# S5 mixer: the cross-block output term of each channel chunk, and the PE/ACT handshakes around it

A Trainium2 kernel in raw Bass, reviewed for correctness before it was run.

## The reference

~~~python
import math
import jax, jax.numpy as jnp
from jax import lax
import numpy as np
D_MODEL = 1024
BATCH = 1
SEQ = 256
DEPTH = 4
N_MIXERS = 3
Q_BLOCK = 128
RMS_EPS = 1e-6
SB_HEADS = 16
SB_HEAD_DIM = D_MODEL // SB_HEADS
S5_GROUP = 16
S5_GROUPS = D_MODEL // S5_GROUP
S5_STATE = 64
S5_DT_MIN = 1e-3
S5_DT_MAX = 1e-1
MLA_HEADS = 16
MLA_NOPE = 64
MLA_ROPE = 32
MLA_V = 64
MLA_Q_RANK = 384
MLA_KV_RANK = 256
ROPE_THETA = 10000.0
D_FF = 2816
N_EXPERTS = 8
TOP_K = 2
D_FF_EXPERT = 1408
N_SB = (DEPTH + 2) // 3
N_S5 = (DEPTH + 1) // 3
N_MLA = DEPTH // 3
N_DENSE = (DEPTH + 1) // 2
N_MOE = DEPTH // 2
kernel_name = 'hybrid_stickbreak_s5_mla_moe_trunk'
def rms_norm(x, g):
    xf = x.astype(jnp.float32)
    y = xf * lax.rsqrt(jnp.mean(xf * xf, axis=-1, keepdims=True) + RMS_EPS)
    return (y * g.astype(jnp.float32)).astype(x.dtype)
def stick_breaking_attention(h, w_qkv, w_o):
    b, l, _ = h.shape
    qkv = (h @ w_qkv).reshape(b, l, 3, SB_HEADS, SB_HEAD_DIM)
    q, k, v = qkv[:, :, 0], qkv[:, :, 1], qkv[:, :, 2]
    scale = SB_HEAD_DIM ** -0.5
    outs = []
    for start in range(0, l, Q_BLOCK):
        end = start + Q_BLOCK
        z = jnp.einsum('bqhd,bkhd->bhqk', q[:, start:end], k[:, :end]).astype(jnp.float32) * scale
        strict = jnp.arange(end)[None, :] < jnp.arange(start, end)[:, None]
        log_one_minus = jnp.where(strict, jax.nn.log_sigmoid(-z), 0.0)
        tail = lax.cumsum(log_one_minus, axis=3, reverse=True) - log_one_minus
        weights = jnp.where(strict, jnp.exp(jax.nn.log_sigmoid(z) + tail), 0.0)
        outs.append(jnp.einsum('bhqk,bkhd->bqhd', weights.astype(v.dtype), v[:, :end]))
    o = jnp.concatenate(outs, axis=1).reshape(b, l, SB_HEADS * SB_HEAD_DIM)
    return o @ w_o
def _complex_affine_combine(prev, nxt):
    a1r, a1i, b1r, b1i = prev
    a2r, a2i, b2r, b2i = nxt
    ar = a2r * a1r - a2i * a1i
    ai = a2r * a1i + a2i * a1r
    br = a2r * b1r - a2i * b1i + b2r
    bi = a2r * b1i + a2i * b1r + b2i
    return (ar, ai, br, bi)
def s5_layer(h, lam_re, lam_im, log_dt, b_re, b_im, c_re, c_im, d_skip, w_glu):
    f32 = jnp.float32
    bsz, l, _ = h.shape
    lam_re = lam_re.astype(f32)
    lam_im = lam_im.astype(f32)
    dt = jnp.exp(log_dt.astype(f32))[:, None]
    mag = jnp.exp(lam_re * dt)
    ang = lam_im * dt
    a_re, a_im = mag * jnp.cos(ang), mag * jnp.sin(ang)
    den = lam_re * lam_re + lam_im * lam_im
    num_re = a_re - 1.0
    f_re = (num_re * lam_re + a_im * lam_im) / den
    f_im = (a_im * lam_re - num_re * lam_im) / den
    b_re = b_re.astype(f32)
    b_im = b_im.astype(f32)
    bb_re = f_re[..., None] * b_re - f_im[..., None] * b_im
    bb_im = f_re[..., None] * b_im + f_im[..., None] * b_re
    u = h.reshape(bsz, l, S5_GROUPS, S5_GROUP).astype(f32)
    bu_re = jnp.einsum('blgc,gpc->lbgp', u, bb_re)
    bu_im = jnp.einsum('blgc,gpc->lbgp', u, bb_im)
    a_re_t = jnp.broadcast_to(a_re, (l, 1) + a_re.shape)
    a_im_t = jnp.broadcast_to(a_im, (l, 1) + a_im.shape)
    _, _, x_re, x_im = lax.associative_scan(_complex_affine_combine, (a_re_t, a_im_t, bu_re, bu_im), axis=0)
    y = (jnp.einsum('lbgp,gcp->blgc', x_re, c_re.astype(f32))
         - jnp.einsum('lbgp,gcp->blgc', x_im, c_im.astype(f32)))
    y = y.reshape(bsz, l, D_MODEL) + d_skip.astype(f32) * h.astype(f32)
    y = jax.nn.gelu(y).astype(h.dtype)
    val, gate = jnp.split(y @ w_glu, 2, axis=-1)
    return val * jax.nn.sigmoid(gate)
def apply_rope(t, cos, sin):
    half = t.shape[-1] // 2
    t1 = t[..., :half].astype(jnp.float32)
    t2 = t[..., half:].astype(jnp.float32)
    return jnp.concatenate([t1 * cos - t2 * sin, t1 * sin + t2 * cos], axis=-1).astype(t.dtype)
def mla_attention(h, w_in, q_norm, w_q_b, kv_norm, w_kv_b, w_o, cos, sin):
    b, l, _ = h.shape
    c = h @ w_in
    q_c = c[..., :MLA_Q_RANK]
    kv_c = c[..., MLA_Q_RANK:MLA_Q_RANK + MLA_KV_RANK]
    k_rope = apply_rope(c[..., MLA_Q_RANK + MLA_KV_RANK:], cos, sin)
    q = (rms_norm(q_c, q_norm) @ w_q_b).reshape(b, l, MLA_HEADS, MLA_NOPE + MLA_ROPE)
    q_nope = q[..., :MLA_NOPE]
    q_rope = apply_rope(q[..., MLA_NOPE:], cos[:, None, :], sin[:, None, :])
    kv = (rms_norm(kv_c, kv_norm) @ w_kv_b).reshape(b, l, MLA_HEADS, MLA_NOPE + MLA_V)
    k_nope, v = kv[..., :MLA_NOPE], kv[..., MLA_NOPE:]
    scale = (MLA_NOPE + MLA_ROPE) ** -0.5
    outs = []
    for start in range(0, l, Q_BLOCK):
        end = start + Q_BLOCK
        s = (jnp.einsum('bqhd,bkhd->bhqk', q_nope[:, start:end], k_nope[:, :end])
             + jnp.einsum('bqhr,bkr->bhqk', q_rope[:, start:end], k_rope[:, :end])).astype(jnp.float32) * scale
        causal = jnp.arange(end)[None, :] <= jnp.arange(start, end)[:, None]
        p = jax.nn.softmax(jnp.where(causal, s, -jnp.inf), axis=-1)
        outs.append(jnp.einsum('bhqk,bkhv->bqhv', p.astype(v.dtype), v[:, :end]))
    o = jnp.concatenate(outs, axis=1).reshape(b, l, MLA_HEADS * MLA_V)
    return o @ w_o
def swiglu(h, w_gate_up, w_down):
    g, u = jnp.split(h @ w_gate_up, 2, axis=-1)
    return (jax.nn.silu(g) * u) @ w_down
def moe_swiglu(h, w_router, b_router, w_gate_up, w_down):
    b, l, d = h.shape
    hf = h.reshape(b * l, d)
    logits = (hf @ w_router).astype(jnp.float32) + b_router.astype(jnp.float32)
    top_v, top_i = lax.top_k(logits, TOP_K)
    top_w = jax.nn.softmax(top_v, axis=-1)
    gates = jnp.sum(jax.nn.one_hot(top_i, N_EXPERTS, dtype=jnp.float32) * top_w[..., None], axis=1)
    out = jnp.zeros((b * l, d), jnp.float32)
    for e in range(N_EXPERTS):
        out = out + gates[:, e:e + 1] * swiglu(hf, w_gate_up[e], w_down[e]).astype(jnp.float32)
    return out.astype(h.dtype).reshape(b, l, d)
def setup_inputs(seed: int = 0) -> dict:
    key = jax.random.key(seed)
    ks = iter(jax.random.split(key, 32))
    f32 = jnp.float32
    def nrm(shape, scale):
        return jax.random.normal(next(ks), shape, f32) * scale
    def gain(shape):
        return 1.0 + 0.05 * jax.random.normal(next(ks), shape, f32)
    state_idx = jnp.arange(S5_STATE, dtype=f32)
    return {
        'x': nrm((BATCH, SEQ, D_MODEL), 1.0),
        'norm_mix': gain((DEPTH, D_MODEL)),
        'norm_ffn': gain((DEPTH, D_MODEL)),
        'final_norm': gain((D_MODEL,)),
        'sb_w_qkv': nrm((N_SB, D_MODEL, 3 * D_MODEL), D_MODEL ** -0.5),
        'sb_w_o': nrm((N_SB, D_MODEL, D_MODEL), D_MODEL ** -0.5),
        's5_lambda_re': -0.5 + 0.01 * jax.random.normal(next(ks), (N_S5, S5_GROUPS, S5_STATE), f32),
        's5_lambda_im': math.pi * state_idx + 0.01 * jax.random.normal(next(ks), (N_S5, S5_GROUPS, S5_STATE), f32),
        's5_log_dt': jax.random.uniform(next(ks), (N_S5, S5_GROUPS), f32, math.log(S5_DT_MIN), math.log(S5_DT_MAX)),
        's5_b_re': nrm((N_S5, S5_GROUPS, S5_STATE, S5_GROUP), (2 * S5_GROUP) ** -0.5),
        's5_b_im': nrm((N_S5, S5_GROUPS, S5_STATE, S5_GROUP), (2 * S5_GROUP) ** -0.5),
        's5_c_re': nrm((N_S5, S5_GROUPS, S5_GROUP, S5_STATE), S5_STATE ** -0.5),
        's5_c_im': nrm((N_S5, S5_GROUPS, S5_GROUP, S5_STATE), S5_STATE ** -0.5),
        's5_d': nrm((N_S5, D_MODEL), 1.0),
        's5_w_glu': nrm((N_S5, D_MODEL, 2 * D_MODEL), D_MODEL ** -0.5),
        'mla_w_in': nrm((N_MLA, D_MODEL, MLA_Q_RANK + MLA_KV_RANK + MLA_ROPE), D_MODEL ** -0.5),
        'mla_q_norm': gain((N_MLA, MLA_Q_RANK)),
        'mla_w_q_b': nrm((N_MLA, MLA_Q_RANK, MLA_HEADS * (MLA_NOPE + MLA_ROPE)), MLA_Q_RANK ** -0.5),
        'mla_kv_norm': gain((N_MLA, MLA_KV_RANK)),
        'mla_w_kv_b': nrm((N_MLA, MLA_KV_RANK, MLA_HEADS * (MLA_NOPE + MLA_V)), MLA_KV_RANK ** -0.5),
        'mla_w_o': nrm((N_MLA, MLA_HEADS * MLA_V, D_MODEL), (MLA_HEADS * MLA_V) ** -0.5),
        'ffn_w_gate_up': nrm((N_DENSE, D_MODEL, 2 * D_FF), D_MODEL ** -0.5),
        'ffn_w_down': nrm((N_DENSE, D_FF, D_MODEL), D_FF ** -0.5),
        'moe_w_router': nrm((N_MOE, D_MODEL, N_EXPERTS), D_MODEL ** -0.5),
        'moe_b_router': nrm((N_MOE, N_EXPERTS), 0.01),
        'moe_w_gate_up': nrm((N_MOE, N_EXPERTS, D_MODEL, 2 * D_FF_EXPERT), D_MODEL ** -0.5),
        'moe_w_down': nrm((N_MOE, N_EXPERTS, D_FF_EXPERT, D_MODEL), D_FF_EXPERT ** -0.5),
    }
def reference(x, norm_mix, norm_ffn, final_norm, sb_w_qkv, sb_w_o,
              s5_lambda_re, s5_lambda_im, s5_log_dt, s5_b_re, s5_b_im, s5_c_re, s5_c_im, s5_d, s5_w_glu,
              mla_w_in, mla_q_norm, mla_w_q_b, mla_kv_norm, mla_w_kv_b, mla_w_o,
              ffn_w_gate_up, ffn_w_down, moe_w_router, moe_b_router, moe_w_gate_up, moe_w_down):
    l = x.shape[1]
    pos = jnp.arange(l, dtype=jnp.float32)
    inv_freq = ROPE_THETA ** (-jnp.arange(0, MLA_ROPE, 2, dtype=jnp.float32) / MLA_ROPE)
    ang = pos[:, None] * inv_freq[None, :]
    cos, sin = jnp.cos(ang), jnp.sin(ang)
    for i in range(DEPTH):
        h = rms_norm(x, norm_mix[i])
        kind, slot = i % N_MIXERS, i // N_MIXERS
        if kind == 0:
            m = stick_breaking_attention(h, sb_w_qkv[slot], sb_w_o[slot])
        elif kind == 1:
            m = s5_layer(h, s5_lambda_re[slot], s5_lambda_im[slot], s5_log_dt[slot], s5_b_re[slot], s5_b_im[slot],
                         s5_c_re[slot], s5_c_im[slot], s5_d[slot], s5_w_glu[slot])
        else:
            m = mla_attention(h, mla_w_in[slot], mla_q_norm[slot], mla_w_q_b[slot], mla_kv_norm[slot],
                              mla_w_kv_b[slot], mla_w_o[slot], cos, sin)
        x = x + m.astype(x.dtype)
        h = rms_norm(x, norm_ffn[i])
        if i % 2 == 0:
            f = swiglu(h, ffn_w_gate_up[i // 2], ffn_w_down[i // 2])
        else:
            f = moe_swiglu(h, moe_w_router[i // 2], moe_b_router[i // 2], moe_w_gate_up[i // 2], moe_w_down[i // 2])
        x = x + f.astype(x.dtype)
    return rms_norm(x, final_norm)
_drawn_inputs = setup_inputs
def setup_inputs(seed=0):
    import zlib
    import numpy as np
    out = dict(_drawn_inputs(seed))
    spreads = {}
    factors = {'s5_lambda_re': 8.0, 'mla_q_norm': 3.749}
    for name, (base, spread) in spreads.items():
        noise = np.random.default_rng([zlib.crc32(name.encode()), seed]).standard_normal(out[name].shape)
        drawn = base * np.exp(spread * noise) if base else spread * noise
        out[name] = __import__('jax').numpy.asarray(drawn.astype(out[name].dtype))
    for name, factor in factors.items():
        out[name] = (out[name] * factor).astype(out[name].dtype)
    return out
~~~

## The kernel before

This version passed the check below.

Parts that the change does not touch are left out, as marked.

~~~python
from contextlib import ExitStack
import numpy as np
import concourse.bass as bass
from concourse import mybir
F32 = mybir.dt.float32
F32R = mybir.dt.float32r
U32 = mybir.dt.uint32
I32 = mybir.dt.int32
ALU = mybir.AluOpType
ACT = mybir.ActivationFunctionType
AX = mybir.AxisListType
P = 128
D = 1024
L = 256
TT = L // P
KC = D // P
EPS = 1e-6
HEADS, HD = 16, 64
PAIRS = HEADS // 2
NOPE, ROPE, MV = 64, 32, 64
QR, KVR = 384, 256
QH = NOPE + ROPE
MLA_SCALE = float(QH) ** -0.5
ST = 32
SG, SS = 16, 64
FF, FE, NE = 2816, 1408, 8
W = 384
SLOT = KC * W
RAW, SPL = 4, 3
NEG = -1.0e30
CAP = P
C_ID, C_POW, C_TRI, C_ONE, C_CAUSAL, C_IOTA, C_LOWER, C_ONES, C_COS, C_SIN = (
    0, 128, 132, 260, 388, 516, 772, 900, 1028, 1060)
C_FIRST = 132
C_END = 1092
TWO_PI = 2.0 * np.pi
PI_A = 6.28125
PI_B = float(np.float32(np.round((TWO_PI - PI_A) * 2 ** 22) / 2 ** 22))
PI_C = float(TWO_PI - PI_A - PI_B)
PI_MAX = 3.1415925
# ... lines 41 to 87 left out
def weight_pieces():
# ... lines 89 to 103 left out
    DCOLS = widths(D)
# ... lines 105 to 142 left out
def hybrid_trunk(nc, consts, gain_cols, w_all, x_in, norm_mix, norm_ffn, final_norm, lam_re_in, lam_im_in,
# ... lines 144 to 146 left out
    DCOLS = widths(D)
    GU_D, GU_E = widths(FF), widths(FE)
    MOE_PIECES = 3 * len(GU_E)
    assert MOE_PIECES % RAW == 0 and MOE_PIECES % SPL == 0
    NP = len(pieces)
    with ExitStack() as ctx:
        def sb(name, shape, dt=F32):
            return ctx.enter_context(nc.sbuf_tensor(name, shape, dt))
        sems = {}
        def sem(name):
            sems[name] = ctx.enter_context(nc.semaphore(name))
            return sems[name]
        PS = ctx.enter_context(nc.psum_tensor("PS", [P, 8, 512], F32))
# ... lines 160 to 180 left out
        def stage(*tensors):
            made = {}
            with ExitStack() as scope:
                for name, shape, dt in tensors:
                    made[name] = scope.enter_context(nc.sbuf_tensor(name, shape, dt))
            return made
        H = ("h", [P, TT, D], F32)
# ... lines 188 to 191 left out
        KB = 256
# ... lines 193 to 237 left out
        tabs = nc.dram_tensor("s5_tables", [KC, P, SLOT], F32, kind="Internal").ap()
        y_mem = nc.dram_tensor("expert_rows", [(NE - 1) * P, D], F32, kind="Internal").ap()
        afd = nc.dram_tensor("s5_rows_af", [ST, 8, P], F32, kind="Internal").ap()
# ... lines 241 to 254 left out
        CHAIN_V = [0]
# ... lines 256 to 273 left out
        def load_piece(sp, p0, de=0):
            if TAB0 <= p0 < base["moe0"]:
                sp.wait_ge(s5_o, p0 + 1 - TAB0 + KC - RAW)
            elif p0 >= RAW:
                sp.wait_ge(lo_done, p0 - RAW + 1 + MOE_PIECES * de)
# ... lines 279 to 282 left out
        def split_hi(act, p0, de=0):
# ... lines 284 to 288 left out
            if p0 >= SPL:
                act.wait_ge(w_used, p0 - SPL + 1 + MOE_PIECES * de)
            act.activation(whi[p0 % SPL][:, 0:n], raw[p0 % RAW][:, 0:n], ACT.Copy).then_inc(hi_done, 1)
        def split_lo(dve, p0, de=0):
            if p0 >= NP:
# ... lines 294 to 298 left out
        FIRST = psize(0) // 2
        def split_first_hi(act):
            act.wait_ge(raw_in[0], 16)
            act.activation(whi[0][:, 0:FIRST], raw[0][:, 0:FIRST], ACT.Copy).then_inc(first_hi, 1)
            act.activation(whi[0][:, FIRST:2 * FIRST], raw[0][:, FIRST:2 * FIRST], ACT.Copy).then_inc(hi_done, 1)
        def split_first_lo(dve):
            dve.wait_ge(first_hi, 1)
# ... lines 306 to 318 left out
        def sp_program(sp):
# ... lines 320 to 345 left out
            for p0 in range(base["s5"] + RAW - 1, base["moe0"]):
                load_piece(sp, p0)
            sp.wait_ge(s5_o, KC)
            moe_loads(sp, 0)
            for p0 in range(base["mla"], base["moe1"]):
# ... lines 351 to 366 left out
        STAGES = ["sb0", "dense0", "s5", "moe0", "mla", "dense1", "sb1", "moe1"]
        def held_back(n, count):
            return range(base[STAGES[n]] + SPL - count, base[STAGES[n]] + SPL) if 1 <= n < 8 else ()
        WHOLE = {2: 0, 3: 1, 7: 2, 8: 3}
        TURNS = [8, 8, 4, 4, 8, 8, 8, 4]
        TP0 = [sum(TURNS[:n]) for n in range(8)]
        LO0 = [TP0[n] - (4 if n > 2 else 0) for n in range(8)]
        AFTER_PROJ = ((6, 0), (7, 0), (2, 0), (3, 0), (4, 0), (5, 0), (6, 1), (7, 1))
        CHUNK_AT = {0: ((0, 0), (1, 0), (2, 0), (3, 0), (7, 0), (4, 0), (5, 0), (6, 0)),
# ... lines 376 to 383 left out
        def turn_x(pe, n, ks):
            for k in ks:
# ... lines 386 to 388 left out
                for t in range(TT):
                    i = pe.transpose(PS[:, bank, half * L + t * P:half * L + (t + 1) * P],
                                     x[:, t, k * P:(k + 1) * P], ident)
                i.then_inc(nrm_tp, 1)
        def rows_sq(act, n):
# ... lines 394 to 397 left out
        def norm_act(act, n):
            if n not in WHOLE:
                if n == 0:
                    act.wait_ge(cols_in, 16)
                for k in range(KC):
                    act.wait_ge(nrm_tp, TP0[n] + k + 1)
                    act.activation(hT_hi[:, k, :], chunk(n, k), ACT.Copy, scale=gain_of(n, k)).then_inc(nrm_hi, 1)
                if n == 0:
                    split_first_hi(act)
# ... lines 407 to 417 left out
            if n in (3, 7):
                act.wait_ge(m_wr, 32 * (n // 4 + 1))
                act.activation(mo["wrh"][:], mo["wr"][:], ACT.Copy).then_inc(m_hi, 1)
            for j in range(4):
                act.wait_ge(nrm_tp, TP0[n] + j + 1)
                if n == 2:
                    act.activation(s5m["hTf"][:, 2 * j:2 * j + 2, :].rearrange("p k l -> p (k l)"), PS[:, j, :],
                                   ACT.Copy).then_inc(nrm_hi, 1)
                else:
                    act.activation(hT_hi[:, 2 * j:2 * j + 2, :].rearrange("p k l -> p (k l)"), PS[:, j, :],
                                   ACT.Copy).then_inc(nrm_hi, 1)
        def mean_sq(dve, n):
            for t in range(TT):
# ... lines 431 to 433 left out
        def norm_dve(dve, n):
            if n not in WHOLE:
# ... lines 436 to 443 left out
                if n in (0, 6):
                    for t in range(TT):
                        dve.wait_ge(nrm_rs, TT * n + t + 1)
                        dve.tensor_scalar(RS_DIAG[:, t, :], ident, stat[:, 2, t:t + 1], None, ALU.mult)\
                            .then_inc(rs_diag, 1)
                for p0 in held_back(n, 2):
# ... lines 450 to 485 left out
        def keep_warm(pe, bank, count):
            for _ in range(count):
                pe.matmul(PS[:, bank, :], ident, cst[:, C_IOTA:C_IOTA + 512], start=True, stop=True,
                          skip_group_check=True)
        WARM_BANK = (None, 7, 0, 4, 0, 7, 0, 7, None)
        def norm_pe(pe, n):
            if n == 0:
                pe.wait_ge(cst_in, 16)
                for t in range(TT):
                    pe.wait_ge(x_in_s[t], 16)
                    for k in range(KC):
                        bank = CHUNK_AT[0][k][0]
                        i = pe.transpose(PS[:, bank, t * P:(t + 1) * P], x[:, t, k * P:(k + 1) * P], ident)
                        if t == TT - 1:
                            i.then_inc(nrm_tp, 1)
# ... lines 501 to 507 left out
            if n == 3:
                pe.wait_ge(s5_pr, 2)
            keep_warm(pe, WARM_BANK[n], 4)
            for t in range(TT):
                pe.wait_ge(nrm_h, TT * WHOLE[n] + t + 1)
                for k in range(KC):
                    o = (k % 2) * L + t * P
                    i = pe.transpose(PS[:, k // 2, o:o + P], h[:, t, k * P:(k + 1) * P], ident)
                    if t == TT - 1 and k % 2:
                        i.then_inc(nrm_tp, 1)
# ... lines 518 to 555 left out
        NB = D // P
        QT, KT, VV = att["qT"], att["kT"], att["vv"]
        AZ, SP_, PW = [att["az0"], att["az1"]], [att["sp0"], att["sp1"]], [att["pw0"], att["pw1"]]
        QKB = ((4, 5, 6), (7, 2, 3))
        QKW = [w // P for _, w in DCOLS]
# ... lines 561 to 564 left out
        RS_DIAG, RS_ROW = att["az0"][:, :, 0:P], gain[:, 0:L]
# ... lines 566 to 686 left out
        def sb_act(act, a, n):
# ... lines 688 to 693 left out
            for i, (c0, w) in enumerate(DCOLS):
                act.wait_ge(w_used, b0 + 6 + i + 1)
                split_hi(act, b0 + 6 + i + SPL)
                act.activation(VV[:, 0, c0:c0 + w], PS[:, (2 * i) % 4, 0:w], ACT.Copy, scale=stat[:, 2, 0:1])\
                    .then_inc(at_va, 1)
            if a == 0:
                s5_par_act(act)
            act.preload_act_table_set("natural_log_exp_and_others")
            for i in range(PAIRS + 2):
# ... lines 703 to 716 left out
                if i >= 2:
                    k = i - 2
                    act.wait_ge(at_pv, PAIRS * a + k + 1)
                    act.activation(hT_hi[:, k, :], PS[:, 6 + k % 2, 0:L], ACT.Copy).then_inc(at_oh, 1)
            proj_act(act, b0 + 9)
        def sb_dve(dve, a, n):
# ... lines 723 to 782 left out
        JD = len(GU_D)
        AHI, ALO = [ff["ahi0"], ff["ahi1"]], [ff["alo0"], ff["alo1"]]
        def numbered(n):
            return {key: s for s, key in enumerate(ffn_order(n))}
        ND, NX = numbered(JD), numbered(len(GU_E))
        def turn_at(j):
            return (4 if j == 1 else 2) * 512
        def dense_pe(pe, f, n):
# ... lines 791 to 823 left out
            for j in range(JD + 2):
# ... lines 825 to 830 left out
                if 1 <= j <= JD:
                    pe.wait_ge(f_mul, JD * f + j)
                    for c in range(GU_D[j - 1][1] // P):
                        for t in range(TT):
                            o = turn_at(j) + c * L + t * P
                            last = pe.transpose(psf[:, o:o + P], ff["act"][:, t, c * P:(c + 1) * P], ident)
                    last.then_inc(f_tp, 1)
                if j == JD:
# ... lines 839 to 860 left out
        def dense_act(act, f, n):
            b0 = base[f"dense{f}"]
            for j in range(JD + 2):
# ... lines 864 to 874 left out
                if 1 <= j <= JD:
                    m = GU_D[j - 1][1] // P * L
                    act.wait_ge(f_tp, JD * f + j)
                    act.activation(AHI[(j - 1) % 2][:, 0:m], psf[:, turn_at(j):turn_at(j) + m], ACT.Copy)\
                        .then_inc(f_hi, 1)
                if 2 <= j < JD:
# ... lines 881 to 902 left out
                p, w = b0 + ND["u", j], GU_D[j][1]
                dve.wait_ge(w_used, p + 1)
                dve.wait_ge(f_silu, JD * f + j + 1)
                for t in range(TT):
                    i = dve.scalar_tensor_tensor(out=ff["act"][:, t, 0:w], in0=PS[:, 2 + t, 0:w],
                                                 scalar=stat[:, 2, t:t + 1], in1=ff["sg"][:, t, 0:w],
                                                 op0=ALU.mult, op1=ALU.mult)
                i.then_inc(f_mul, 1)
                if j < JD - 1:
                    split_lo(dve, p + SPL)
            low_part(JD - 1)
            split_lo(dve, b0 + ND["u", JD - 1] + SPL)
            if f == 0:
                s5_taps_dve(dve, JD - 1)
            for half in range(2):
                c = slice(half * 512, half * 512 + 512)
                for t in range(TT):
                    if (half, t) == (1, TT - 1):
                        dve.wait_ge(w_used, b0 + 3 * JD)
                    else:
                        dve.wait_ge(f_down, 3 * f + 2 * half + t + 1)
                    i = dve.tensor_tensor(x[:, t, c], x[:, t, c], PS[:, 4 + 2 * t + half, :], ALU.add)
                    if half == 1:
                        i.then_inc(x_up, 1)
        s5_ld, s5_a, s5_g, s5_rows, s5_parT, s5_parE = (sem("s5_ld"), sem("s5_a"), sem("s5_g"), sem("s5_rows"),
                                                        sem("s5_parT"), sem("s5_parE"))
        s5_rd, s5_af, s5_bs = sem("s5_rd"), sem("s5_af"), [sem("s5_bs0"), sem("s5_bs1")]
        s5_pa, s5_gp, s5_gd, s5_dec = sem("s5_pa"), sem("s5_gp"), sem("s5_gd"), sem("s5_dec")
        s5_gw, s5_ww, s5_cn = sem("s5_gw"), sem("s5_ww"), sem("s5_cn")
        s5_tw = [sem("s5_tw0"), sem("s5_tw1")]
        s5_in, s5_m, s5_x, s5_o, s5_y1, s5_k, s5_ke, s5_dd = (
            sem("s5_in"), sem("s5_m"), sem("s5_x"), sem("s5_o"), sem("s5_y1"), sem("s5_k"), sem("s5_ke"), sem("s5_dd"))
        s5_cv, s5_ac, s5_ge, s5_yh, s5_yl, s5_sg, s5_pr = (
            sem("s5_cv"), sem("s5_ac"), sem("s5_ge"), sem("s5_yh"), sem("s5_yl"), sem("s5_sg"), sem("s5_pr"))
        T_G, T_W, T_B, T_R = slice(0, 1280), slice(1280, 2304), slice(2304, 2560), slice(2560, 3072)
        def tab_g(c):
            return table(c)[:, T_G].rearrange("p (r q i o) -> p r q i o", r=4, q=2, i=5)
        def tab_b(c):
            return table(c)[:, T_B].rearrange("p (r q o) -> p r q o", r=4, q=2)
        def tab_w(c):
            return table(c)[:, T_W].rearrange("p (n q s) -> p n q s", n=4, q=2)
        def tab_r(c):
            return table(c)[:, T_R].rearrange("p (a l) -> p a l", a=2)
        R = setup["r_w"]
        r_dtb = setup["r_dt"][:].rearrange("t (g a) -> t g a", a=1).to_broadcast([ST, 2, SS])
        def row(i):
            return R[:, i, :]
        def row2(i):
            return R[:, i, :].rearrange("t (g p) -> t g p", g=2)
        LRDT, ANG, KK, RED, TMP, ABS, A_RE, A_IM, DEN, MAG, CO, SI, F_RE, F_IM = range(14)
        RG = [0]
        def glink(pool, ins):
            RG[0] += 1
            ins.then_inc(chain_g, 1)
            pool.wait_ge(chain_g, RG[0])
        def s5_setup_pool(pool):
            pool.dma_start(setup["r_lr"][:], lam_re_in[0].rearrange("(t g) p -> t (g p)", g=2)).then_inc(s5_ld, 16)
            pool.dma_start(setup["r_li"][:], lam_im_in[0].rearrange("(t g) p -> t (g p)", g=2)).then_inc(s5_ld, 16)
            pool.dma_start(setup["r_ldt"][:], log_dt_in[0].rearrange("(t g) -> t g", g=2)).then_inc(s5_ld, 16)
        def s5_setup_pool2(pool):
            lr, li = setup["r_lr"], setup["r_li"]
            g2 = lambda t: t[:].rearrange("t (g p) -> t g p", g=2)
            pool.wait_ge(cst_in, 16)
            pool.wait_ge(s5_a, 1)
# ... lines 967 to 1019 left out
        def s5_par_pe(pe):
            pe.wait_ge(s5_rows, 1)
            for q, src in enumerate((MAG, CO, SI, F_RE, F_IM)):
                last = pe.transpose(PS[:, 6, q * ST:(q + 1) * ST], row(src), ident[0:ST, 0:ST])
            last.then_inc(s5_parT, 1)
        def s5_par_act(act):
            act.wait_ge(s5_parT, 1)
            act.activation(s5_par[:].rearrange("p a t -> p (a t)"), PS[:, 6, 0:5 * ST], ACT.Copy)\
                .then_inc(s5_parE, 1)
        def s5_turns_dve(dve, part):
# ... lines 1030 to 1085 left out
        def s5_tables_pool(pool):
# ... lines 1087 to 1102 left out
            for c in range(KC):
# ... lines 1104 to 1110 left out
                A = lambda t: t[:, four, :].rearrange("p t (o u) -> p t o u", o=1).to_broadcast(shape)
                B = lambda t: t[:, four, :].rearrange("p t (v o) -> p t v o", o=1).to_broadcast(shape)
# ... lines 1113 to 1127 left out
            for b in range(2):
                pool.wait_ge(s5_tw[b], 16 * (KC // 2))
            pool.memset(s5m["decay"][:, :, :, 0:1], 0.0)
            pool.memset(s5m["kb"][:], 0.0)
            glink(pool, pool.memset(s5m["xx"][:], 0.0))
            for c in range(2):
                s5_decay_pool(pool, c).then_inc(s5_dec, 1)
        def s5_decay_pool(pool, c):
            m = s5_par[:, 0, 4 * c:4 * c + 4].rearrange("p (t a) -> p t a", a=1).to_broadcast([P, 4, L // 4 - 1])
            return pool.tensor_copy(s5m["decay"][:, c % 2, :, 1:], m)
        def s5_pool(pool):
            for c in range(2, KC):
                pool.wait_ge(s5_x, c - 1)
                s5_decay_pool(pool, c).then_inc(s5_dec, 1)
        def s5_powers_dve(dve, c):
# ... lines 1143 to 1160 left out
            dve.tensor_copy(o[:, :, :, 0, :], cn_)
            dve.tensor_tensor(o[:, :, 0, 1:5, :], cr, pr, ALU.mult)
            link(dve.tensor_tensor(tmp, ci, pi, ALU.mult))
            dve.tensor_tensor(o[:, :, 1, 1:5, :], cr, pi, ALU.mult)
            link(dve.tensor_tensor(o[:, :, 0, 1:5, :], o[:, :, 0, 1:5, :], tmp, ALU.subtract))
            link(dve.tensor_tensor(tmp, ci, pr, ALU.mult))
            dve.tensor_tensor(o[:, :, 1, 1:5, :], o[:, :, 1, 1:5, :], tmp, ALU.add).then_inc(s5_gp, 1)
            CHAIN_V[0] = k[0]
        def s5_taps_dve(dve, c):
            k = [CHAIN_V[0]]
            def link(ins):
                k[0] += 1
                ins.then_inc(chain_v, 1)
                dve.wait_ge(chain_v, k[0])
            o = ff["g_out"][:, T_W].rearrange("p (n q s) -> p n q s", n=4, q=2)
            tmp, af = ff["g_tmp"][:].rearrange("p (n s) -> p n s", n=4), ff["t_af"]
            bt = ff["t_bt"][:, 0:256].rearrange("p (q a s) -> p q a s", q=2, a=1)
            dve.wait_ge(s5_af, 80 * (c + 1))
            if c >= 1:
                dve.wait_ge(s5_ww, 16 * c)
                dve.wait_ge(s5_gp, c + 1)
            b0, b1 = (bt[:, q].to_broadcast([P, 4, P]) for q in range(2))
            dve.tensor_tensor(o[:, :, 0], af[:, :, 0], b0, ALU.mult)
            link(dve.tensor_tensor(tmp, af[:, :, 1], b1, ALU.mult))
            dve.tensor_tensor(o[:, :, 1], af[:, :, 1], b0, ALU.mult)
            link(dve.tensor_tensor(o[:, :, 0], o[:, :, 0], tmp, ALU.add))
            link(dve.tensor_tensor(tmp, af[:, :, 0], b1, ALU.mult))
            CHAIN_V[0] = k[0]
            dve.tensor_tensor(o[:, :, 1], o[:, :, 1], tmp, ALU.subtract).then_inc(s5_gd, 1)
        def s5_pe(pe):
            hTf, xx, kb, y1 = s5m["hTf"], s5m["xx"], s5m["kb"], s5m["y1"]
            by4 = lambda a: a.rearrange("p (k i) -> p k i", i=4)
            def inputs(c):
                table_in(pe, c)
                if c == 0:
                    pe.wait_ge(nrm_hi, TP0[2] + 4)
                else:
                    pe.wait_ge(s5_m, c)
                w, u = tab_w(c), by4(hTf[:, c, :])
                for q in range(2):
                    for j in range(4):
                        for r in range(4):
                            v = slice(32 * r, 32 * r + 32)
                            last = pe.matmul(PS[:, r, 64 * q:64 * q + 64], w[v, 3 - j, q, :], u[v, :, j],
                                             start=(j == 0), stop=(j == 3), skip_group_check=True)
                last.then_inc(s5_in, 1)
            def kernels(c):
                if c >= 1:
                    pe.wait_ge(s5_ke, c)
                g, b = tab_g(c), tab_b(c)
                for q in range(2):
                    for r in range(4):
                        last = pe.matmul(PS[32 * r:32 * r + 32, 6, 0:P], b[:, r, q, :],
                                         g[:, r, q, 0:4, :].rearrange("p i o -> p (i o)"), start=(q == 0), stop=(q == 1),
                                         skip_group_check=True)
                last.then_inc(s5_k, 1)
            def within(c):
                pe.wait_ge(s5_ke, c + 1)
                pe.wait_ge(s5_dd, c + 1)
                if c >= 2:
                    pe.wait_ge(s5_ge, c - 1)
                o, u = PS[:, 5 + 2 * (c % 2), 0:L], hTf[:, c, :]
                pe.matmul(o, s5m["dd"][:, c % 2, :], u, start=True, stop=False, skip_group_check=True)
                for d in range(4):
                    last = pe.matmul(by4(o)[:, :, d:4], kb[:, c % 2, d, :], by4(u)[:, :, 0:4 - d], start=False,
                                     stop=False, skip_group_check=True)
                last.then_inc(s5_cv, 1)
            def outputs(c):
                pe.wait_ge(s5_x, c + 1)
                if c >= 1:
                    pe.wait_ge(s5_y1, c)
                g = tab_g(c)
                o = PS[0:64, 4, :].rearrange("p (i o) -> p i o", i=4)
                for r in range(4):
                    for q in range(2):
                        last = pe.matmul(o[:, :, 32 * r:32 * r + 32], xx[:, c % 2, q, r, :], g[:, r, q, 1:5, :],
                                         start=(q == 0), stop=(q == 1), skip_group_check=True)
                last.then_inc(s5_o, 1)
            def joined(c):
                pe.wait_ge(s5_y1, c + 1)
                o = by4(PS[:, 5 + 2 * (c % 2), 0:L])
                for i in range(4):
                    last = pe.matmul(o[:, :, i], y1[0:64, c % 2, i * P:(i + 1) * P], ident[0:64, 0:64], start=False,
                                     stop=(i == 3), skip_group_check=True)
                last.then_inc(s5_ac, 1)
            for i in range(KC + 2):
                if i < KC:
                    inputs(i)
                if i >= 2:
                    joined(i - 2)
                if i < KC:
                    kernels(i)
                if 1 <= i <= KC:
                    within(i - 1)
                    outputs(i - 1)
            b0 = base["s5"]
            for i, (c0, w) in enumerate(DCOLS):
                for q in range(2):
                    p = b0 + 2 * i + q
                    piece_ready(pe, p)
                    if i == 2 and q == 0:
                        pe.wait_ge(s5_pr, 1)
                    wp = wpiece(p, KC, w)
                    for t in range(TT):
                        for k in range(KC):
                            if i == 0 and q == 0 and t == 0:
                                pe.wait_ge(s5_yl, k + 1)
                            last = split3(pe, PS[:, 4 * (i % 2) + 2 * q + t, 0:w],
                                          at((hT_hi, hT_lo), slice(None), k, slice(t * P, (t + 1) * P)),
                                          at(wp, slice(None), k, slice(None)), k == 0, k == KC - 1)
                    last.then_inc(w_used, 1)
        def s5_act(act):
            act.wait_ge(s5_rd, 32)
            act.wait_ge(s5_dec, 2)
            act.wait_ge(s5_gw, 16 * KC)
            act.wait_ge(s5_ww, 16 * KC)
            for i in range(KC + 2):
                if i >= 2:
                    k = i - 2
                    act.wait_ge(s5_ac, k + 1)
                    if k >= 2:
                        act.wait_ge(s5_yl, k - 1)
                    act.activation(s5m["yt"][:, k % 2, :], PS[:, 5 + 2 * (k % 2), 0:L], ACT.Gelu_apprx_tanh)\
                        .then_inc(s5_ge, 1)
                    act.wait_ge(s5_ge, k + 1)
                    act.activation(hT_hi[:, k, :], s5m["yt"][:, k % 2, :], ACT.Copy).then_inc(s5_yh, 1)
                if i < KC:
                    if i >= 2:
                        act.wait_ge(s5_cv, i - 1)
                    act.activation(s5m["dd"][:, i % 2, :], ident, ACT.Copy, scale=dT[:, i:i + 1]).then_inc(s5_dd, 1)
                    act.wait_ge(s5_k, i + 1)
                    for r in range(4):
                        v = slice(32 * r, 32 * r + 32)
                        last = act.activation(s5m["kb"][v, i % 2, :, v], PS[v, 6, 0:P].rearrange("p (d o) -> p d o", d=4),
                                              ACT.Copy)
                    last.then_inc(s5_ke, 1)
                if 1 <= i <= KC:
                    k = i - 1
                    act.wait_ge(s5_o, k + 1)
                    if k >= 2:
                        act.wait_ge(s5_ac, k - 1)
                    act.activation(s5m["y1"][0:64, k % 2, :], PS[0:64, 4, :], ACT.Copy).then_inc(s5_y1, 1)
            b0 = base["s5"]
            for i, (c0, w) in enumerate(DCOLS):
                split_hi(act, b0 + 2 * i + SPL)
                act.wait_ge(w_used, b0 + 2 * i + 2)
                if i >= 1:
                    act.wait_ge(s5_pr, i)
                g = 4 * (i % 2) + 2
                act.activation(s5g["sgl"][:, :, 0:w], PS[:, g:g + 2, 0:w], ACT.Sigmoid).then_inc(s5_sg, 1)
                if i < len(DCOLS) - 1:
                    split_hi(act, b0 + 2 * i + 1 + SPL)
        def s5_dve(dve):
            vk = [CHAIN_V[0]]
            def mark(ins):
                vk[0] += 1
                ins.then_inc(chain_v, 1)
                return vk[0]
            def low(k):
                dve.wait_ge(s5_yh, k + 1)
                dve.tensor_tensor(hT_lo[:, k, :], s5m["yt"][:, k % 2, :], hT_hi[:, k, :].bitcast(F32), ALU.subtract)\
                    .then_inc(s5_yl, 1)
            mm, vv, zz, pp, xx, decay = (s5m[k] for k in ("mm", "vv_", "zz", "pp", "xx", "decay"))
            k3 = lambda a: a.rearrange("p (r k) -> p r k", r=4)
            dve.wait_ge(s5_gw, 16 * KC)
            dve.wait_ge(s5_ww, 16 * KC)
            for c in range(KC):
                rot = tab_r(c).rearrange("p a (r k) -> p a r k", r=4)
                dve.wait_ge(s5_in, c + 1)
                for q in range(2):
                    e = PS[:, 0:4, 64 * q:64 * q + 64].rearrange("p (a r) k -> p a r k", a=1).to_broadcast([P, 2, 4, 64])
                    last = dve.tensor_tensor(mm[:, q].rearrange("p a (r k) -> p a r k", r=4), e, rot, ALU.mult)
                last.then_inc(s5_m, 1)
                dve.wait_ge(s5_m, c + 1)
                n = mark(dve.tensor_tensor(vv[:, 0, :], mm[:, 0, 0, :], mm[:, 1, 1, :], ALU.subtract))
                n2 = mark(dve.tensor_tensor(vv[:, 1, :], mm[:, 0, 1, :], mm[:, 1, 0, :], ALU.add))
# ... lines 1337 to 1345 left out
                if c >= 2:
                    dve.wait_ge(s5_o, c - 1)
                dve.wait_ge(chain_v, n)
                now, then = slice(1, 64), slice(0, 63)
                dve.tensor_tensor(xx[:, c % 2, 0, :, now], k3(pp[:, 0, 0, :])[:, :, then], k3(pp[:, 1, 1, :])[:, :, then], ALU.add)
                dve.tensor_tensor(xx[:, c % 2, 1, :, now], k3(pp[:, 1, 0, :])[:, :, then], k3(pp[:, 0, 1, :])[:, :, then],
                                  ALU.subtract).then_inc(s5_x, 1)
                if c >= 3:
                    low(c - 3)
# ... lines 1355 to 1359 left out
            for i, (c0, w) in enumerate(DCOLS):
                if i < len(DCOLS) - 1:
                    split_lo(dve, b0 + 2 * i + SPL)
                dve.wait_ge(s5_sg, i + 1)
                v = 4 * (i % 2)
                dve.tensor_tensor(s5g["prod"][:, :, 0:w], PS[:, v:v + 2, 0:w], s5g["sgl"][:, :, 0:w], ALU.mult)\
                    .then_inc(s5_pr, 1)
                dve.wait_ge(s5_pr, i + 1)
                for t in range(TT):
                    ins = dve.tensor_tensor(x[:, t, c0:c0 + w], x[:, t, c0:c0 + w], s5g["prod"][:, t, 0:w], ALU.add)
# ... lines 1370 to 1398 left out
        def s5_loads(sp):
            for c in range(KC):
# ... lines 1401 to 1405 left out
                else:
                    sp.wait_ge(s5_o, c - RAW + 1)
                sp.dma_start(table(c)[:], tabs[c]).then_inc(raw_in[(TAB0 + c) % RAW], 16)
        m_wr, m_hi, m_lo, m_ge, m_ovf = sem("m_wr"), sem("m_hi"), sem("m_lo"), sem("m_ge"), sem("m_ovf")
# ... lines 1410 to 1434 left out
        JE = len(GU_E)
        MHI, MLO = [mo["mhi0"], mo["mhi1"]], [mo["mlo0"], mo["mlo1"]]
        IOTA = cst[:, C_IOTA:C_IOTA + P]
        YG = fetched["yg"]
# ... lines 1439 to 1441 left out
        def moe_pe(pe, m, n):
# ... lines 1443 to 1450 left out
            for t in range(TT):
                last = pe.transpose(PS[:, 5, t * NE:(t + 1) * NE], mo["lgt"][:, t * P:(t + 1) * P], ident[0:NE, 0:NE])
            last.then_inc(m_pe, 1)
            keep_warm(pe, 1, 2)
# ... lines 1455 to 1476 left out
            def turn_tokens(e):
                g = NE * m + e
                pe.wait_ge(ex.copied, g + 1)
                for k in range(KC):
                    last = pe.transpose(PS[:, 6 + k // 4, (k % 4) * P:(k % 4 + 1) * P],
                                        mo["gt"][:, k * P:(k + 1) * P], ident)
                    if k % 4 == 3:
                        last.then_inc(ex.g, 1)
# ... lines 1485 to 1493 left out
            def expert(e, first, last_e, par):
# ... lines 1495 to 1505 left out
                def turn(j):
# ... lines 1507 to 1509 left out
                    for c in range(GU_E[j][1] // P):
                        last = pe.transpose(PS[:, 3, c * P:(c + 1) * P], mo["mact"][:, c * P:(c + 1) * P], ident)
                    last.then_inc(ex.tp, 1)
                def down(j, between=None):
# ... lines 1514 to 1537 left out
                if last_e:
                    pe.wait_ge(ex.yhi, g)
                    for t in range(TT):
                        last = pe.transpose(PS[:, 5, t * P:(t + 1) * P], mo["pick"][:, t, :].bitcast(F32), ident)
                    last.then_inc(ex.pt, 1)
                for j in range(1, JE):
# ... lines 1544 to 1564 left out
        def moe_act(act, m, n):
            for t in range(TT):
                act.activation(mo["hh"][:, t, :], h[:, t, :], ACT.Copy).then_inc(m_hi, 1)
            act.wait_ge(m_dve, 3 * m + 2)
            act.activation(mo["gw"][:, :, 1:2], mo["gw"][:, :, 0:1], ACT.Exp).then_inc(m_ge, 1)
            def gathered(e):
                act.wait_ge(ex.gr, NE * m + e + 1)
                act.activation(mo["gt"][:], psf[:, 3072:4096], ACT.Copy).then_inc(ex.copied, 1)
            def ghi(e, par):
                g = NE * m + e
                for i in range(2):
                    act.wait_ge(ex.g, 2 * g + i + 1)
                    act.activation(hT_hi[:, 4 * i:4 * i + 4, par * P:par * P + P], PS[:, 6 + i, :].rearrange("p (k s) -> p k s", k=4),
                                   ACT.Copy).then_inc(ex.ghi, 1)
            def expert(e, first, last_e, par):
                g = NE * m + e
# ... lines 1581 to 1586 left out
                for j in range(JE + 1):
# ... lines 1588 to 1596 left out
                    if j == 0:
                        sp_("u", 0)
                        if last_e:
                            act.wait_ge(ex.pt, 2 * m + 1)
                            act.activation(mo["put"][:].rearrange("p t s -> p (t s)"), PS[:, 5, 0:L], ACT.Copy)\
                                .then_inc(ex.put, 1)
                        continue
                    wm = GU_E[j - 1][1]
                    act.wait_ge(ex.tp, JE * g + j)
                    act.activation(MHI[(j - 1) % 2][:, 0:wm], PS[:, 3, 0:wm], ACT.Copy).then_inc(ex.ahi, 1)
                    if j < JE:
                        if j == JE - 1 and not last_e:
# ... lines 1609 to 1614 left out
                if last_e:
                    act.wait_ge(ex.pt, 2 * m + 2)
                    act.activation(mo["yhi"][:, 0:512], PS[:, 4, :], ACT.Copy).then_inc(ex.put, 1)
                used("d", JE - 1)
                if last_e:
                    act.activation(mo["yhi"][:, 512:1024], PS[:, 5, :], ACT.Copy).then_inc(ex.yhi, 1)
                else:
                    if not first:
                        act.wait_ge(ex.stored, 16 * ((NE - 1) * m + e))
                    act.activation(mo["ysb"][:], psf[:, 2048:3072], ACT.Copy).then_inc(ex.yhi, 1)
                    sp_("d", JE - 1)
            gathered(0)
# ... lines 1627 to 1810 left out
        HB = FE // P
# ... lines 1812 to 1822 left out
        SCB = (1, 3, 6, 7)
# ... lines 1824 to 1826 left out
        def rest_pe(pe, m):
            r = rest[m]
            with pe.If(tokens_left(pe, m)):
                pe.wait_ge(ex.xa, 4 * (m + 1))
                with pe.Fori(0, NE) as e:
# ... lines 1832 to 1837 left out
                    for t in range(TT):
                        last = pe.transpose(PS[:, 5, t * P:(t + 1) * P], ov["opick"][:, t, :], ident)
                    last.then_inc(r.moved, 1)
                    with pe.Fori(0, HB) as j:
# ... lines 1842 to 1919 left out
        CN = QR + KVR
        HG = HEADS // 2
# ... lines 1922 to 2059 left out
        def mla_act(act):
# ... lines 2061 to 2072 left out
            kr = PS[NOPE:QH, 7, 0:L].rearrange("p (a l) -> p a l", a=1).to_broadcast([ROPE, HG, L])
            act.activation(kTm[NOPE:QH, 0:HG, :], kr, ACT.Copy).then_inc(l_kr, 1)
            for i in range(2):
                act.wait_ge(w_used, b0 + 3 + 2 * i)
# ... lines 2077 to 2082 left out
                for j in range(0, 4, 2):
                    act.activation(kTm[0:NOPE, HG * i + 2 * j:HG * i + 2 * j + 2, :],
                                   PS[0:NOPE, 4 + j, :].rearrange("p (a l) -> p a l", a=2), ACT.Copy).then_inc(l_ke, 1)
                act.wait_ge(w_used, b0 + 4 + 2 * i)
                act.activation(vm[:, 0, 512 * i:512 * i + 512], PS[:, 0, :], ACT.Copy).then_inc(l_va, 1)
                split_hi(act, b0 + 3 + 2 * i + SPL)
                for j in range(0, 4, 2):
                    act.wait_ge(l_qt, 4 * i + j + 1)
                    act.activation(qTm[:, HG * i + 2 * j:HG * i + 2 * j + 2, :],
                                   PS[0:QH, 4 + j, :].rearrange("p (a l) -> p a l", a=2), ACT.Copy).then_inc(l_qe, 1)
            for i in range(HEADS + 5):
                if i < HEADS:
# ... lines 2095 to 2309 left out
_INS = ["x", "norm_mix", "norm_ffn", "final_norm", "s5_lambda_re", "s5_lambda_im", "s5_log_dt",
        "s5_bc", "s5_skip", "mla_q_norm", "mla_kv_norm", "moe_w_router", "moe_b_router",
        "moe_w_gate_up", "moe_w_down"]
def kernel(**inputs):
# ... lines 2314 to 2321 left out
    args = [nc.dram_tensor(name, a.shape, F32, kind="ExternalInput").ap() for name, a in arrays.items()]
    for name in _INS:
        a = np.ascontiguousarray(inputs[name])
        arrays[f"in_{name}"] = a
        args.append(nc.dram_tensor(f"in_{name}", a.shape, mybir.dt.from_np(a.dtype), kind="ExternalInput").ap())
    args.append(nc.dram_tensor("out_0", [1, L, D], F32, kind="ExternalOutput").ap())
# ... lines 2328 to 2331 left out
~~~

## The change

The S5 output for a chunk is a within-block part plus a part carried in from the block states `xx`. Previously the carried part was built with block index on partitions in PSUM bank 4, copied to `y1` by ScalarE, and turned back by identity matmuls. The new code makes the table `g` the stationary operand and `xx` the moving one, so each product lands in channel-major layout and accumulates straight into the bank `within` has just filled. This removes the `y1` copy, the `joined` step and the semaphores `s5_y1` and `s5_ac`. The Gelu now waits on `s5_o`.

~~~diff
--- before.py
+++ after.py
@@ -929,12 +929,12 @@
         s5_rd, s5_af, s5_bs = sem("s5_rd"), sem("s5_af"), [sem("s5_bs0"), sem("s5_bs1")]
         s5_pa, s5_gp, s5_gd, s5_dec = sem("s5_pa"), sem("s5_gp"), sem("s5_gd"), sem("s5_dec")
         s5_gw, s5_ww, s5_cn = sem("s5_gw"), sem("s5_ww"), sem("s5_cn")
         s5_tw = [sem("s5_tw0"), sem("s5_tw1")]
-        s5_in, s5_m, s5_x, s5_o, s5_y1, s5_k, s5_ke, s5_dd = (
-            sem("s5_in"), sem("s5_m"), sem("s5_x"), sem("s5_o"), sem("s5_y1"), sem("s5_k"), sem("s5_ke"), sem("s5_dd"))
-        s5_cv, s5_ac, s5_ge, s5_yh, s5_yl, s5_sg, s5_pr = (
-            sem("s5_cv"), sem("s5_ac"), sem("s5_ge"), sem("s5_yh"), sem("s5_yl"), sem("s5_sg"), sem("s5_pr"))
+        s5_in, s5_m, s5_x, s5_o, s5_k, s5_ke, s5_dd = (
+            sem("s5_in"), sem("s5_m"), sem("s5_x"), sem("s5_o"), sem("s5_k"), sem("s5_ke"), sem("s5_dd"))
+        s5_cv, s5_ge, s5_yh, s5_yl, s5_sg, s5_pr = (
+            sem("s5_cv"), sem("s5_ge"), sem("s5_yh"), sem("s5_yl"), sem("s5_sg"), sem("s5_pr"))
         T_G, T_W, T_B, T_R = slice(0, 1280), slice(1280, 2304), slice(2304, 2560), slice(2560, 3072)
         def tab_g(c):
             return table(c)[:, T_G].rearrange("p (r q i o) -> p r q i o", r=4, q=2, i=5)
         def tab_b(c):
@@ -1187,9 +1187,9 @@
             link(dve.tensor_tensor(tmp, af[:, :, 0], b1, ALU.mult))
             CHAIN_V[0] = k[0]
             dve.tensor_tensor(o[:, :, 1], o[:, :, 1], tmp, ALU.subtract).then_inc(s5_gd, 1)
         def s5_pe(pe):
-            hTf, xx, kb, y1 = s5m["hTf"], s5m["xx"], s5m["kb"], s5m["y1"]
+            hTf, xx, kb = s5m["hTf"], s5m["xx"], s5m["kb"]
             by4 = lambda a: a.rearrange("p (k i) -> p k i", i=4)
             def inputs(c):
                 table_in(pe, c)
                 if c == 0:
@@ -1226,29 +1226,19 @@
                                      stop=False, skip_group_check=True)
                 last.then_inc(s5_cv, 1)
             def outputs(c):
                 pe.wait_ge(s5_x, c + 1)
-                if c >= 1:
-                    pe.wait_ge(s5_y1, c)
                 g = tab_g(c)
-                o = PS[0:64, 4, :].rearrange("p (i o) -> p i o", i=4)
-                for r in range(4):
-                    for q in range(2):
-                        last = pe.matmul(o[:, :, 32 * r:32 * r + 32], xx[:, c % 2, q, r, :], g[:, r, q, 1:5, :],
-                                         start=(q == 0), stop=(q == 1), skip_group_check=True)
-                last.then_inc(s5_o, 1)
-            def joined(c):
-                pe.wait_ge(s5_y1, c + 1)
                 o = by4(PS[:, 5 + 2 * (c % 2), 0:L])
                 for i in range(4):
-                    last = pe.matmul(o[:, :, i], y1[0:64, c % 2, i * P:(i + 1) * P], ident[0:64, 0:64], start=False,
-                                     stop=(i == 3), skip_group_check=True)
-                last.then_inc(s5_ac, 1)
-            for i in range(KC + 2):
+                    for q in range(2):
+                        for r in range(4):
+                            last = pe.matmul(o[32 * r:32 * r + 32, :, i], g[:, r, q, 1 + i, :], xx[:, c % 2, q, r, :],
+                                             start=False, stop=(q == 1), skip_group_check=True)
+                last.then_inc(s5_o, 1)
+            for i in range(KC + 1):
                 if i < KC:
                     inputs(i)
-                if i >= 2:
-                    joined(i - 2)
                 if i < KC:
                     kernels(i)
                 if 1 <= i <= KC:
                     within(i - 1)
@@ -1276,9 +1266,9 @@
             act.wait_ge(s5_ww, 16 * KC)
             for i in range(KC + 2):
                 if i >= 2:
                     k = i - 2
-                    act.wait_ge(s5_ac, k + 1)
+                    act.wait_ge(s5_o, k + 1)
                     if k >= 2:
                         act.wait_ge(s5_yl, k - 1)
                     act.activation(s5m["yt"][:, k % 2, :], PS[:, 5 + 2 * (k % 2), 0:L], ACT.Gelu_apprx_tanh)\
                         .then_inc(s5_ge, 1)
@@ -1293,14 +1283,8 @@
                         v = slice(32 * r, 32 * r + 32)
                         last = act.activation(s5m["kb"][v, i % 2, :, v], PS[v, 6, 0:P].rearrange("p (d o) -> p d o", d=4),
                                               ACT.Copy)
                     last.then_inc(s5_ke, 1)
-                if 1 <= i <= KC:
-                    k = i - 1
-                    act.wait_ge(s5_o, k + 1)
-                    if k >= 2:
-                        act.wait_ge(s5_ac, k - 1)
-                    act.activation(s5m["y1"][0:64, k % 2, :], PS[0:64, 4, :], ACT.Copy).then_inc(s5_y1, 1)
             b0 = base["s5"]
             for i, (c0, w) in enumerate(DCOLS):
                 split_hi(act, b0 + 2 * i + SPL)
                 act.wait_ge(w_used, b0 + 2 * i + 2)
~~~

## The check

The check is the build for the chip, then a run in the instruction-level simulator with its race detector on. The run must end, and the outputs must be finite and agree with the reference within bounds. The ways it can end:

A. it passes
B. a data race: two accesses to the same memory (SBUF, PSUM or DRAM) that nothing orders, a PSUM bank conflict among them
C. a semaphore race: a wait that different increments can meet, or an increment or clear that is not ordered with a wait and can change what the wait sees
D. deadlock or hang: instructions wait on each other for ever, whether the build finds the cycle, the simulator stops, or the run times out
E. NaN or inf turns up in an output or on the way
F. wrong values: finite, but they differ from the reference by more than the check allows
G. a read of memory that was never written or still holds another tile's data, or an access out of bounds
H. the build refuses the kernel: no space, an operand or instruction that the hardware rules do not allow, or a check of the builder such as low-precision accumulation
I. the chip stops the program with an error

## The review, before the run

**Algebra and shapes.** The old path gave y1[k, i, 32r+o] = Σ xx[s, q, r, k]·g[s, r, q, 1+i, o], and `joined` added its transpose to `o[:, :, i]`. The new matmul has a 128x32 stationary `g[:, r, q, 1 + i, :]`, a 128x64 moving `xx[:, c % 2, q, r, :]` and a 32x64 output `o[32 * r:32 * r + 32, :, i]`. It adds the same sum to the same element. Column 0 of `xx` is still the memset zero.

**Operand legality.** K=128, M=32 with output at partitions 0/32/64/96 is the form `kernels` already uses (`PS[32 * r:32 * r + 32, 6, 0:P]`, stationary `b[:, r, q, :]`). The stride-4 PSUM output was already used by `joined`. `xx` and `g` were already paired in one matmul, so swapping their roles brings no new dtype mix.

**PSUM accumulation, the least trusted place.** All 32 matmuls use `start=False`, so the written bits must already be set. `within(c)` runs just before on PE. Its `dd` matmul has `start=True` over 128 partitions and columns 0:L, so all four quadrants have bits on all 256 columns. The Trainium skill's PSUM page says the bits are per quadrant and column, and that the stop flag has no observable effect. A `stop=True` at i=0 followed by `start=False` at i=1 therefore still accumulates, and `skip_group_check=True` silences the group check. No `start=True` touches that bank before Gelu reads it.

**Banks 5/7.** Gelu(k) waits `s5_o >= k+1`, raised by the last matmul of `outputs(k)`; PE completes in order. Reuse by `within(c)` waits `s5_ge >= c-1`, which is Gelu(c-2). While ACT reads one bank, PE can only be writing the other.

**Other banks.**
- Bank 6: `kernels(c)` waits `s5_ke >= c`. Safe.
- Banks 0–3: `inputs(c)` waits `s5_m >= c`. Safe.
- Bank 4 is now idle until GLU trip i=1, after every `s5_yl`.

**SBUF reuse.**
- `xx[c%2]`: DVE waits `s5_o >= c-1`, so `outputs(c-2)` has read it. Safe.
- `dd` and `kb`: ACT trip i waits `s5_cv >= i-1`, which is `within(i-2)`. This never depended on `s5_y1`.
- Table slots: SP waits `s5_o >= c-RAW+1`. `outputs` is still PE's last reader of the table. DVE's `tab_r` read precedes `s5_x`, which `outputs` waits for.
- `yt`: ACT waits `s5_yl >= k-1`. Safe.
- `hT_hi` and `hT_lo`: the GLU matmuls wait `s5_yl >= k+1`. Safe.

**Counts.** `s5_o` still rises once per chunk, to 8, so the SP waits up to `KC` are met. PE now makes 9 trips, with `outputs(7)` in trip 8. ACT keeps 10 trips, and Gelu(7) in trip 9 needs `s5_o` 8. `s5_ge`, `s5_yh` and `s5_yl` still reach 8.

**Deadlock.**
- PE trip i needs `s5_m >= i`, `s5_ke >= i`, `s5_dd >= i`, `s5_ge >= i-2` and `s5_x >= i`. These come from DVE trip i-1 and ACT trip i-1 or earlier.
- ACT trip i needs `outputs(i-2)` from PE trip i-1 and `kernels(i)`, which precedes any need for ACT trip i. It also needs `low(i-4)`, done in DVE trip i-1.
- DVE trip c needs `inputs(c)` and `outputs(c-2)`. `low(c-3)` needs ACT trip c-1.
- Every edge points backward, so there is no cycle. ACT's removed wait on `s5_o` in trip i returns as the Gelu wait in trip i+1.

**Leftovers.** All visible uses of `s5_y1`, `s5_ac` and `joined` are gone. The `y1` tensor may remain declared, which is harmless. A use in an elided line would be a build failure, but nothing visible suggests one.

**Numerics.** The products remain fp32, with only the summation order changed. A router flip from a difference near 1e-7 is improbable.

Chances: A 88%, B 3%, C 1%, D 2%, E 0.5%, F 2.5%, G 0.5%, H 2%, I 0.5%.
Forecast: A

## The result

The version passed the check. It also gave the right result on a Trainium2 chip.

## Which parts matter

Each of these was run through the same check:

- the change without its part at lines 933 to 936 (from `s5_in, s5_m, s5_x, s5_o, s5_y1, s5_k, s5_ke, s5_dd = (`) of the kernel before: passed the check

## Why

The change moves the carried part of the S5 output from a detour into direct accumulation. The old path went through PSUM bank 4, a ScalarE copy to `y1` and identity matmuls. The new one adds into the bank that `within` has just filled. It passed, and it was also right on the chip.

**Accumulation with `start=False`.** All 32 new matmuls rely on written bits that are already set. In PE program order `within(c)` comes immediately before `outputs(c)`. Its first matmul, `pe.matmul(o, s5m["dd"][:, c % 2, :], u, start=True, ...)`, covers 128 partitions and columns 0:L of the same bank. The Trainium skill's PSUM page keeps one bit per 32-partition quadrant and column. So that matmul sets every bit that the 32-row outputs `o[32 * r:32 * r + 32, :, i]` need.

A natural slip was to carry over `start=(q == 0)` from the old `outputs`. Each such matmul would overwrite the within-block sum at its 64 columns, giving finite wrong values (not run).

**Indices.** The old `joined` added column o of the copied block, transposed, to time 4k+i of channel o. The new product has `g[:, r, q, 1 + i, :]` stationary and `xx[:, c % 2, q, r, :]` moving. It contracts the same state partitions and lands on channel 32r+o at that time. The `1 + i` matches the old slice `1:5`. Using `i` instead would have applied the wrong power of the state matrix (not run).

**Reader of banks 5 and 7.** Gelu(k) now waits `act.wait_ge(s5_o, k + 1)`, raised by the last matmul of `outputs(k)`. For k up to 5 the next writer of that bank is `within(k+2)`, which waits `pe.wait_ge(s5_ge, c - 1)`, that is, Gelu(k). For k of 6 and 7 it is the GLU matmuls of trip i=1, which come after the `s5_yl` waits. Moving the Gelu's wait from `s5_ac` to `s5_cv` would have let ScalarE read while PE was still accumulating (not run).

**Counts.** `s5_o` still rises once per chunk. With `range(KC + 1)`, PE makes trips 0 to 8, and trip 8 runs `outputs(7)`, so the count reaches 8. Gelu(7) and the SP line `sp.wait_ge(s5_o, KC)` both need that 8. With `range(KC)` the count would stop at 7, short of what both need (not run).

**Buffers freed by `s5_o`.** VectorE rewrites `xx[c % 2]` after `dve.wait_ge(s5_o, c - 1)`, when `outputs(c-2)` has read it. Table slots are reloaded after `sp.wait_ge(s5_o, c - RAW + 1)`. In the old code `outputs` was already the last PE reader of `g` and `xx`, so the meaning of `s5_o` for these two is unchanged.

**Progress.** The ACT and DVE work that PE trip i waits for is of trip i-1 or earlier. ACT trip i needs `outputs(i-2)`, which PE does in trip i-1, and `kernels(i)`, which stands in PE trip i before any wait on ACT trip i.

**The partial run.** With the semaphore declarations at lines 933 to 936 left as they were, the change also passes. Removing `s5_y1` and `s5_ac` is therefore tidying, and correctness rests on the PE and ACT edits. Because the full change builds without those names, no code that the build executes still uses them.

The evidence gives no output error, no margin and no timing. It does not show how much the kernel gained. None of the slips above was run.

## On a chip

A simulator pass leaves open whether the silicon's written bits behave as modelled, since the Trainium skill's PSUM page says a broken accumulation group gives wrong numbers and no error. Here the reported chip run gave the right result, which is consistent with the quadrant-and-column reading. It does not tell that reading from per-element bits, because the `dd` matmul writes every element that the new matmuls add to. How many chip runs were made is not shown.

## The review in hindsight

The forecast was right. The deciding step was taking `start=False` on all 32 matmuls as the riskiest place and closing it with the `start=True` matmul of `within`, which covers "all four quadrants" and "all 256 columns". Rebuilding the wait cycle trip by trip, with `outputs(7)` placed in PE trip 8, closed the other serious risk.

One step is loose at its edge: "It also needs `low(i-4)`, done in DVE trip i-1". The DVE loop has trips 0 to 7, so for ACT trip 9 that names a trip 8 that does not exist. `low(5)` must come after the loop, in lines left out above. The change does not touch `low` or its waits, so the conclusion stands.

The remark that the products remain fp32 also goes beyond the visible lines, because the declaration of `xx` is not shown. The stronger point was made under operand legality: `xx` and `g` were already paired in one matmul.

## What to carry to other kernels

When a change folds a separate product into a PSUM bank that another group opened, find the `start=True` matmul and check that its group has written every partition and column the new matmuls touch, with no later `start=True` on those quadrants of that bank before the last of the new matmuls, and none that overwrites those columns before the read. Touching the quadrant is not enough, because the bits are per quadrant and a partition it did not write would be added onto stale data. Then move the reader's wait to the semaphore of the new last writer, and recount that semaphore to the final trip of the shortened loop. For each buffer that semaphore releases, check that its increment still follows the buffer's last reader.
